# A change to a kernel

A Trainium2 kernel in Tile for eight cores. Each change is traced through the code before it is run; then its result is given, and at the end why.

## The inputs

From the reference program:

~~~python
D_MODEL = 2048
BATCH = 1
SEQ = 256
DEPTH = 1
A_HEADS = 16
A_HEAD_DIM = 128
A_KV_RANK = 256
IDX_HEADS = 16
IDX_DIM = 64
TOPK_MAX = 256
Q_BLOCK = 128
M_HEADS = 8
M_QK_DIM = 128
M_V_DIM = 256
M_CHUNK = 64
N_GROUPS = 4
EXPERTS_PER_GROUP = 4
N_EXPERTS = N_GROUPS * EXPERTS_PER_GROUP
TOP_K_IN_GROUP = 2
EXPERT_FF = 512
PLE_DIM = 256
LN_EPS = 1e-5
DN_ALPHA = (2 * DEPTH) ** 0.25
DN_BETA = (8 * DEPTH) ** -0.25
_SPLITS = (
    ('a_q', A_HEADS * A_HEAD_DIM),
    ('a_ckv', A_KV_RANK),
    ('i_q', IDX_HEADS * IDX_DIM),
    ('i_k', IDX_DIM),
    ('i_w', IDX_HEADS),
    ('m_q', M_HEADS * M_QK_DIM),
    ('m_k', M_HEADS * M_QK_DIM),
    ('m_v', M_HEADS * M_V_DIM),
    ('m_o', M_HEADS * M_V_DIM),
    ('m_i', M_HEADS),
    ('m_f', M_HEADS),
    ('g_a', D_MODEL),
    ('g_m', D_MODEL),
)
IN_WIDTH = sum(n for _, n in _SPLITS)
kernel_name = 'hybrid_dsa_mlstm_hmoe_deepnorm'
F32 = jnp.float32
~~~

The reference program's inputs, by name, type and shape, before any split over the cores:

~~~text
x: bfloat16 [1, 256, 2048]
p: bfloat16 [1, 1, 256, 256]
w_in: bfloat16 [1, 2048, 13664]
kv_norm: bfloat16 [1, 256]
w_ukv: bfloat16 [1, 256, 256]
m_i_bias: bfloat16 [1, 8]
m_f_bias: bfloat16 [1, 8]
w_proj_a: bfloat16 [1, 2048, 2048]
w_proj_m: bfloat16 [1, 2048, 2048]
w_out: bfloat16 [1, 2048, 2048]
ln1_g: bfloat16 [1, 2048]
ln1_b: bfloat16 [1, 2048]
w_grp: bfloat16 [1, 2048, 4]
b_grp: bfloat16 [1, 4]
w_exp: bfloat16 [1, 2048, 16]
b_exp: bfloat16 [1, 16]
w_gate: bfloat16 [1, 16, 2048, 512]
w_up: bfloat16 [1, 16, 2048, 512]
w_down: bfloat16 [1, 16, 512, 2048]
w_ple: bfloat16 [1, 256, 2048]
w_ple_gate: bfloat16 [1, 2048, 2048]
ln2_g: bfloat16 [1, 2048]
ln2_b: bfloat16 [1, 2048]
~~~

## The kernel

This version passes the check below. Parts that the changes do not touch are left out, as marked.

~~~python
import numpy as np
import concourse.bass as bass
import concourse.tile as tile
from concourse import mybir
from concourse.kernels.custom_comms.mesh import (
    tile_mesh_allgather_device,
    tile_mesh_alltoall_device,
)
from concourse.kernels.custom_comms.operand import DstId, remote_transfer
from concourse.kernels.custom_comms.subchip_allgather import plan
from concourse.libnrt import TRN2_NUM_CORES_PER_NODE, PhysicalAddress
BF = mybir.dt.bfloat16
F32 = mybir.dt.float32
I32 = mybir.dt.int32
ALU = mybir.AluOpType
ACT = mybir.ActivationFunctionType
AX = mybir.AxisListType
PE = mybir.EngineType.PE
DVE = mybir.EngineType.DVE
ACTE = mybir.EngineType.Activation
G8 = [list(range(8))]
NEG = -1.0e30
ALPHA = 2.0 ** 0.25
EPS = 1e-5
ALL = ("core_a", "core_b", "hbm")
SLOTS = 128
DEPTH = 768
def input_shard_spec():
    col = (None, None, ALL)
    return {
        "w_proj_a": col,
        "w_proj_m": col,
        "w_out": col,
        "w_ple_gate": col,
        "w_ple": col,
        "w_gate": (None, ALL, None, None),
        "w_up": (None, ALL, None, None),
        "w_down": (None, ALL, None, None),
    }
def kernel(tc, ins, outs):
    nc = tc.nc
    out = outs[0]
    with (
        tc.sbuf_pool(name="wp", bufs=1) as wp,
        tc.sbuf_pool(name="gp", bufs=1) as gp,
        tc.sbuf_pool(name="cp", bufs=1) as cp,
        tc.sbuf_pool(name="sp", bufs=1) as sp,
        tc.psum_pool(name="pp", bufs=1) as pp,
    ):
        pid = nc.sync.partition_id()
        pv = nc.vector.partition_id()
        pt_ = nc.tensor.partition_id()
        pg = nc.gpsimd.partition_id()
        def W():
            return wp.tile([128, 16, 256], BF, name="wt", tag="w", bufs=12)
        def G(shape, name, dt=BF):
            return gp.tile(shape, dt, name=name, tag="g", bufs=3)
        def H(shape, name, dt=BF):
            return gp.tile(shape, dt, name=name, tag="h", bufs=6)
        def PS(shape, dt=F32):
            return pp.tile(shape, dt, name="ps", tag="ps", bufs=8)
        def C(shape, dt, name, tag=None):
            return cp.tile(shape, dt, name=name, tag=tag or name)
        def S(shape, dt, name, tag=None, bufs=1):
            return sp.tile(shape, dt, name=name, tag=tag or name, bufs=bufs)
        mm = nc.tensor.matmul
        streams = iter(f"s{i}" for i in range(32))
        def gather(o, i, pattern, sizes=None):
            tile_mesh_allgather_device(tc, o, i, pattern, sizes, replica_groups=G8, stream=next(streams))
        def exchange(o, i, pattern):
            tile_mesh_alltoall_device(tc, o, i, pattern, replica_groups=G8, stream=next(streams))
        def pair_exchange(dst, src):
            alike = plan(2, 0) == plan(2, 1)
            node = TRN2_NUM_CORES_PER_NODE
            with tc.collective(replica_groups=G8, shared_outs=[dst[:]], sems=2) as cc:
                passed = cc.remote_sem_update_broadcast(cc.sems[1]).ins
                for arm in tc.SwitchCoreId([mybir.EngineType.Pool], n=node if alike else 4 * node):
                    me = plan(2, arm.node_id_4 & 1)[arm.pa.phys]
                    sends = []
                    for to, w in enumerate(me.writes):
                        pa = PhysicalAddress.from_phys(w.dst)
                        sends.append(remote_transfer(dst_ids=[DstId(rid=pa.rid, pnc=pa.pnc)], dma_engine_mask=w.engines,
                                                     remote_sem=cc.sems[0].sem, src=src[:, to, :], dst=dst[:, me.rank, :]))
                    cc.remote_dma_fused(sends)
                cc.wait_inc(cc.sems[0], 16, acquire=[dst[:]])
                cc.wait_inc(cc.sems[1], passed.remote_sem_inc(), acquire=[dst[:]])
        queue = []
        def load(o, i, kb=512, depth=1536):
            ins_ = nc.sync.dma_start(out=o, in_=i)
            ahead = 0
            for name, size in reversed(queue):
                ahead += size
                if ahead + kb > depth:
                    tc.add_manual_dep(ins_.ins, name,
                                      mybir.DependencyInfo(mybir.DependencyClass.Sync, mybir.DependencyReason.DATA),
                                      reason="bounded DMA queue")
                    break
            queue.append((ins_.ins.name, kb))
        def small(o, i, eng=None):
            (eng or nc.sync).dma_start(out=o, in_=i)
        def load2(w, src, depth=1024):
            for q in range(4):
                load(w[:, q * 4:(q + 1) * 4, :], src[:, q * 4:(q + 1) * 4, :], 256, depth)
        def load4(w, src, depth=DEPTH):
            for q in range(8):
                load(w[:, q * 2:(q + 1) * 2, :], src[:, q * 2:(q + 1) * 2, :], 128, depth)
        x = G([128, 2, 2048], "x")
        xsrc = ins["x"][0].rearrange("(t p) d -> p t d", p=128)
        for q in range(4):
            load(x[:, :, q * 512:(q + 1) * 512], xsrc[:, :, q * 512:(q + 1) * 512], 256, 4096)
        win = ins["w_in"][0].rearrange("(k p) c -> p k c", p=128)
        rows = C([32, 128], BF, "rows")
        small(rows[0:16, :], ins["ln1_g"][0].rearrange("(k p) -> k p", p=128), nc.scalar)
        small(rows[16:32, :], ins["ln1_b"][0].rearrange("(k p) -> k p", p=128), nc.scalar)
        mib8 = C([1, 2, 8], BF, "mib8")
        small(mib8[:, 0, :], ins["m_i_bias"][:, :], nc.scalar)
        small(mib8[:, 1, :], ins["m_f_bias"][:, :], nc.scalar)
        waq = W()
        load2(waq, win[:, :, bass.ds(pid * 256, 256)], 4096)
        wkr = C([128, 2, 2, 16], BF, "wkr", "wrg")
        wrow = ins["w_in"][0, bass.ds(pid * 256, 256), :].rearrange("(j p) c -> p j c", p=128)
        small(wkr[:, :, 0, :], wrow[:, :, 3392:3408])
        small(wkr[:, :, 1, :], wrow[:, :, 9552:9568])
        wv = W()
        load2(wv, win[:, :, bass.ds(pid * 256 + 5456, 256)], 4096)
        wciq = W()
        load(wciq[:, :, 0:64], win[:, :, 3328:3392], 512, 4096)
        kvb = C([32, 1], BF, "kvb")
        small(kvb[:], ins["kv_norm"][0, bass.ds(pid * 32, 32)].unsqueeze(1))
        load(wciq[:, :, 64:96], win[:, :, bass.ds(pid * 32 + 2048, 32)], 256, 4096)
        load(wciq[:, :, 128:256], win[:, :, bass.ds(pid * 128 + 2304, 128)], 1024, 4096)
        wo = W()
        load2(wo, win[:, :, bass.ds(pid * 256 + 7504, 256)], 2048)
        wukv = C([128, 2, 256], BF, "wukv", "t_PT")
        wqk = W()
        load2(wqk, win[:, :, bass.ds((pid % 2) * 1024 + (pid // 2) * 256 + 3408, 256)])
        ptk = C([128, 2, 256], BF, "ptk")
        small(ptk[:], ins["p"][0, 0].rearrange("(t p) d -> p t d", t=2))
        wple = C([128, 2, 256], BF, "wple")
        small(wple[:], ins["w_ple"][0].rearrange("(k p) c -> p k c", p=128))
        wga = W()
        load2(wga, win[:, :, bass.ds(pid * 256 + 9568, 256)])
        wrg = C([128, 16, 4], BF, "wrg")
        small(wrg[:], ins["w_grp"][0].rearrange("(p k) c -> p k c", k=16))
        wre = C([128, 16, 16], BF, "wre")
        small(wre[:], ins["w_exp"][0].rearrange("(p k) c -> p k c", k=16))
        gba = C([128, 2, 16], BF, "gba")
        small(gba[:, 0, :], ins["ln1_g"][0].rearrange("(p k) -> p k", k=16))
        small(gba[:, 1, :], ins["ln1_b"][0].rearrange("(p k) -> p k", k=16))
        wgm = W()
        load2(wgm, win[:, :, bass.ds(pid * 256 + 11616, 256)])
        wro = C([128, 2, 20], BF, "wro")
        small(wro[:, :, 0:4], ins["w_grp"][0, bass.ds(pid * 256, 256), :].rearrange("(j p) c -> p j c", p=128))
        small(wro[:, :, 4:20], ins["w_exp"][0, bass.ds(pid * 256, 256), :].rearrange("(j p) c -> p j c", p=128))
        br = C([128, 20], BF, "br")
        small(br[:, 0:4], ins["b_grp"][0].partition_broadcast(128))
        small(br[:, 4:20], ins["b_exp"][0].partition_broadcast(128))
        wpm = W()
        load2(wpm, ins["w_proj_m"][0].rearrange("(k p) c -> p k c", p=128))
        lnc = C([128, 2, 256], BF, "lnc")
        small(lnc[:, 0, :], ins["ln1_g"][0, bass.ds(pid * 256, 256)].partition_broadcast(128))
        small(lnc[:, 1, :], ins["ln1_b"][0, bass.ds(pid * 256, 256)].partition_broadcast(128))
        ln2 = C([8, 2, 256], BF, "ln2")
        small(ln2[:, 0, :], ins["ln2_g"][0].rearrange("(c f) -> c f", c=8))
        small(ln2[:, 1, :], ins["ln2_b"][0].rearrange("(c f) -> c f", c=8))
        wpa = W()
        load2(wpa, ins["w_proj_a"][0].rearrange("(k p) c -> p k c", p=128))
        wout = W()
        load2(wout, ins["w_out"][0].rearrange("(k p) c -> p k c", p=128))
        wpg = W()
        load4(wpg, ins["w_ple_gate"][0].rearrange("(k p) c -> p k c", p=128))
        wgt, wup, wdn = {}, {}, {}
        for e in range(2):
            for hf in range(2):
                wgt[e, hf] = W()
                load4(wgt[e, hf], ins["w_gate"][0, e].rearrange("(k p) f -> p k f", p=128)[:, :, hf * 256:(hf + 1) * 256])
                wup[e, hf] = W()
                load4(wup[e, hf], ins["w_up"][0, e].rearrange("(k p) f -> p k f", p=128)[:, :, hf * 256:(hf + 1) * 256])
        for q in range(4):
            wt = W()
            wdn[q] = wt[:].rearrange("p (j x) b -> p j (x b)", j=8)
            for g in range(2):
                for e in range(2):
                    c = q * 512 + g * 256
                    load(wdn[q][:, e * 4:(e + 1) * 4, g * 256:(g + 1) * 256],
                         ins["w_down"][0, e].rearrange("(j p) d -> p j d", p=128)[:, :, c:c + 256], 256, 1536)
        ones_f = C([128, 256], F32, "ones_f")
        nc.vector.memset(ones_f[:], 1.0)
        warmz = C([128, 256], BF, "warmz")
        nc.vector.memset(warmz[:], 0.0)
        ones_b = C([128, 128], BF, "ones_b")
        nc.vector.memset(ones_b[:], 1.0)
        identf = C([128, 128], F32, "identf")
        nc.gpsimd.affine_select(out=identf[:], in_=ones_f[:, 0:128], compare_op=ALU.is_equal, fill=0.0,
                                base=0, pattern=[[-1, 128]], channel_multiplier=1)
        identb = C([128, 128], BF, "identb")
        nc.vector.tensor_copy(identb[:], identf[:])
        selp = []
        for t in range(2):
            it = S([128, 128], I32, "it", "f1", 6)
            nc.gpsimd.iota(it[:], pattern=[[0, 4], [1, 32]], base=256 - t, channel_multiplier=-2)
            nc.vector.tensor_single_scalar(it[:], it[:], 31, ALU.bitwise_and)
            st = C([128, 128], F32, f"selp{t}")
            nc.vector.tensor_single_scalar(st[:], it[:], 0, ALU.is_equal)
            selp.append(st)
        it8 = S([8, 128], I32, "it8", "f1", 6)
        nc.gpsimd.iota(it8[:], pattern=[[1, 128]], base=128, channel_multiplier=-1)
        nc.vector.tensor_single_scalar(it8[:], it8[:], 7, ALU.bitwise_and)
        sel8 = C([8, 128], BF, "sel8")
        nc.vector.tensor_single_scalar(sel8[:], it8[:], 0, ALU.is_equal)
        bd = C([128, 16, 8], F32, "bd")
        nc.vector.memset(bd[:], 0.125)
        nc.gpsimd.affine_select(out=bd[:], in_=bd[:], compare_op=ALU.is_ge, fill=0.0,
                                base=0, pattern=[[-8, 16], [0, 8]], channel_multiplier=1)
        nc.gpsimd.affine_select(out=bd[:], in_=bd[:], compare_op=ALU.is_ge, fill=0.0,
                                base=7, pattern=[[8, 16], [0, 8]], channel_multiplier=-1)
        cwide = S([128, 480], F32, "cwide", "hm", 2)
        nc.vector.memset(cwide[:], 0.0)
        for b in range(4):
            sl = cwide[b * 32:(b + 1) * 32, :]
            nc.gpsimd.affine_select(out=sl, in_=sl, compare_op=ALU.is_ge, fill=NEG,
                                    base=224, pattern=[[-1, 480]], channel_multiplier=1)
        cbias = C([128, 256], F32, "cbias")
        nc.vector.tensor_copy(cbias[:], cwide[:, bass.ds(224 - pv * 32, 256)])
        tri = C([128, 2, 256], BF, "tri")
        nc.vector.memset(tri[:], 0.0)
        nc.gpsimd.affine_select(out=tri[:], in_=tri[:], compare_op=ALU.is_ge, fill=NEG,
                                base=0, pattern=[[-128, 2], [1, 256]], channel_multiplier=-1)
        mant = C([3, 2], F32, "mant")
        parts, rest = [], np.float32(2.0) ** np.float32(-0.5)
        for _ in range(3):
            hi = np.float32(np.uint32(np.frombuffer(np.float32(rest).tobytes(), np.uint32)[0] & 0xFFFF0000).view(np.float32))
            parts.append(float(hi))
            rest = np.float32(rest - hi)
        assert float(rest) == 0.0
        nc.vector.memset(mant[:, 0:1], parts[2])
        nc.vector.memset(mant[:, 1:2], 0.0)
        for p_, cols in ((1, (parts[1], 0.0)), (0, (parts[0], 1.0))):
            for j_ in range(2):
                nc.gpsimd.affine_select(out=mant[:, j_:j_ + 1], in_=mant[:, j_:j_ + 1], compare_op=ALU.is_gt, fill=cols[j_],
                                        base=-p_, pattern=[[0, 1]], channel_multiplier=1)
        slpf = S([3, 16, 32], BF, "slpf", "gw", 1)
        for h in range(0, 16, 2):
            nc.gpsimd.memset(slpf[:, h:h + 2, :], 2.0 ** -(h // 2))
        slp = C([3, 16, 32], BF, "slp")
        for j_ in range(2):
            nc.vector.tensor_scalar(slp[:, j_::2, :], slpf[:, j_::2, :], mant[:, j_:j_ + 1], 1.0 if j_ == 0 else 0.5, ALU.mult, ALU.mult)
        keyi = S([128, 256], I32, "keyi", "f1", 6)
        nc.gpsimd.iota(keyi[:], pattern=[[1, 256]], base=0, channel_multiplier=0)
        keyr = C([3, 256], BF, "keyr")
        nc.vector.tensor_copy(keyr[:], keyi[0:3, :])
        iota_s = C([128, 256], BF, "iota_s")
        nc.vector.tensor_copy(iota_s[:], keyi[:])
        triu = C([128, 128], BF, "triu")
        nc.gpsimd.affine_select(out=triu[:], in_=ones_f[:, 0:128], compare_op=ALU.is_gt, fill=0.0,
                                base=0, pattern=[[1, 128]], channel_multiplier=-1)
        it4 = S([32, 4], I32, "it4", "f1", 6)
        nc.gpsimd.iota(it4[:], pattern=[[-1, 4]], base=64, channel_multiplier=1)
        nc.vector.tensor_single_scalar(it4[:], it4[:], 3, ALU.bitwise_and)
        sel4 = C([32, 4], F32, "sel4")
        nc.vector.tensor_single_scalar(sel4[:], it4[:], 0, ALU.is_equal)
        oh = C([32, 64], F32, "oh")
        nc.vector.memset(oh[:], 0.0)
        nc.vector.tensor_copy(oh[:, 0:1], sel4[:, 2:3])
        nc.vector.tensor_copy(oh[:, 32:33], sel4[:, 3:4])
        nhalf = C([128, 2], F32, "nhalf")
        nc.vector.memset(nhalf[:], -0.5)
        epsc = C([128, 1], F32, "epsc")
        nc.vector.memset(epsc[:], EPS)
        one1 = C([1, 1], F32, "one1")
        nc.vector.memset(one1[:], 1.0)
        def warm(n):
            if n:
                ps = PS([128, 256])
                for _ in range(n):
                    mm(ps[:], lhsT=warmz[:, 0:128], rhs=warmz[:], start=True, stop=True)
        def table(func):
            t_ = S([1, 1], F32, "tbl", "tbl", 4)
            nc.scalar.activation(t_[:], one1[:], func)
        order = tc.manual_schedule(engines={PE, DVE, ACTE})
        order.__enter__()
        warm(8)
        xT = G([128, 16, 256], "xT")
        for q in range(4):
            pst = PS([128, 4, 2, 128], BF)
            for kk in range(4):
                for t in range(2):
                    nc.tensor.transpose(pst[:, kk, t, :], x[:, t, (q * 4 + kk) * 128:(q * 4 + kk + 1) * 128], identb[:])
            dst = xT[:, q * 4:q * 4 + 4, :].rearrange("p k c -> p (k c)")
            src = pst[:].rearrange("p k t c -> p (k t c)")
            if q % 2 == 0:
                nc.vector.tensor_copy(dst, src)
            else:
                nc.scalar.copy(dst, src)
            warm(2 if q < 3 else 9)
        def projT(w, c0, k0=0, k1=16, ps=None):
            ps = PS([128, 256]) if ps is None else ps
            for k in range(k0, k1):
                mm(ps[:], lhsT=w[:, k, c0:c0 + 128], rhs=xT[:, k, :], start=k == 0, stop=k == 15)
            return ps
        qT = C([128, 2, 256], BF, "qT", "t_qT")
        qps = [projT(waq, h * 128, 0, 8) for h in range(2)]
        for h in range(2):
            projT(waq, h * 128, 8, 16, qps[h])
            nc.scalar.mul(qT[:, h, :], qps[h][:], 128.0 ** -0.5)
        xc = C([128, 2, 256], BF, "xc")
        nc.gpsimd.tensor_copy(xc[:], x[:, :, bass.ds(pg * 256, 256)])
        wkp = C([128, 2, 8, 4], BF, "wkp", "lngf")
        nc.scalar.copy(wkp[:, :, :, 0:2], wkr[:, :, 0, :].rearrange("p j (s f) -> p j s f", f=2))
        nc.scalar.copy(wkp[:, :, :, 2:4], wkr[:, :, 1, :].rearrange("p j (f s) -> p j s f", f=2))
        ps = PS([32, 256])
# ... lines 312 to 327 left out
        ps = PS([128, 256])
# ... lines 329 to 342 left out
        ps = projT(wciq, 128)
# ... lines 344 to 352 left out
        ps = PS([128, 2, 2])
# ... lines 354 to 356 left out
        def othproj(t, k0, k1, ps):
            for k in range(k0, k1):
                mm(ps[:], lhsT=xT[:, k, t * 128:(t + 1) * 128], rhs=wo[:, k, :], start=k == 0, stop=k == 15)
# ... lines 360 to 419 left out
        ps = PS([128, 32], BF)
# ... lines 421 to 433 left out
        def topk(n):
            for _ in range(n):
                m8 = S([128, 8], F32, "m8", bufs=2)
                nc.vector.max(out=m8[:], in_=wk[:])
                nc.vector.match_replace(out=wk[:], in_to_replace=m8[:], in_values=wk[:], imm_value=-3.0e38)
        topk(5)
        ps = projT(wqk, 128)
# ... lines 441 to 444 left out
        ps = PS([128, 2, 128], BF)
# ... lines 446 to 450 left out
        def mixgate(w, ct, tg, k0=0, k1=16, ps=None):
            ps = projT(w, ct * 128, k0, k1, ps)
            if k1 == 16:
                nc.scalar.activation(tg[:, ct, :], ps[:], ACT.Tanh, scale=0.5)
            return ps
        psM = PS([128, 256])
        mm(psM[:], lhsT=ones_f[0:1, 0:128], rhs=nM[:], start=True, stop=True)
# ... lines 458 to 473 left out
        PT = C([128, 2, 256], BF, "PT", "t_PT")
# ... lines 475 to 503 left out
        def logits0(g):
            ps = PS([128, 256])
            mm(ps[:], lhsT=qg[:, g * 4:(g + 1) * 4, :].rearrange("p h i -> p (h i)"), rhs=kT[:].rearrange("p t c -> p (t c)"), start=True, stop=False)
            mm(ps[:], lhsT=slp[:, g * 4:(g + 1) * 4, :].rearrange("p h i -> p (h i)"), rhs=keyr[:], start=False, stop=False)
            lgs[g] = ps
        mxs, prs, sms = {}, {}, {}
        def logits1(g):
            mm(lgs[g][:], lhsT=identb[:], rhs=mb[:], start=False, stop=True)
            mxs[g] = S([128, 1], F32, "mx", bufs=4)
            nc.vector.tensor_reduce(mxs[g][:], lgs[g][:], AX.X, ALU.max, negate=True)
            prs[g] = S([128, 256], F32, "pr", "f1", 6)
            if g % 2 == 0:
                sms[g // 2] = S([128, 2], F32, "sm", bufs=2)
            nc.scalar.activation(prs[g][:], lgs[g][:], ACT.Exp, bias=mxs[g][:], accum_out=sms[g // 2][:, g % 2:g % 2 + 1])
        def norm(g):
            if g % 2 == 0:
                nc.vector.reciprocal(sms[g // 2][:], sms[g // 2][:])
            prbs[g] = S([128, 256], BF, "prb", bufs=6)
            nc.vector.tensor_scalar(prbs[g][:], prs[g][:], sms[g // 2][:, g % 2:g % 2 + 1], None, ALU.mult)
        def flip(g):
            pst = PS([128, 2, 128], BF)
            for t in range(2):
                nc.tensor.transpose(pst[:, t, :], prbs[g][:, t * 128:(t + 1) * 128], identb[:])
            prT = S([128, 2, 128], BF, "prT", "prb", bufs=6)
            nc.scalar.copy(prT[:], pst[:])
            prTs[g] = prT
        def pv_(g):
            ps = PS([128, 128])
            for t in range(2):
                mm(ps[:], lhsT=vtok[:, t, :], rhs=prTs[g][:, t, :], start=t == 0, stop=t == 1)
            nc.vector.tensor_copy(yaT[:, g, :], ps[:])
# ... lines 535 to 537 left out
        ps = PS([128, 2, 256], BF)
# ... lines 539 to 574 left out
        for h in range(2):
# ... lines 576 to 579 left out
            t2 = S([128, 2, 128], F32, "t2", "f1", 6)
            hs = slice(h * 128, (h + 1) * 128)
            nc.vector.scalar_tensor_tensor(t2[:], tga[:, :, hs], 1.0, ps[:], ALU.add, ALU.mult)
            mixT = S([128, 2, 128], BF, "mixT", bufs=2)
            nc.vector.tensor_tensor(mixT[:], t2[:], mtmp[:, :, hs], ALU.add)
            mixg[h] = H([128, 16, 128], "mixg")
            gather(mixg[h][:].rearrange("p (r c) i -> p r (c i)", r=8), mixT[:].rearrange("p c i -> p (c i)"), "R p f -> S p R f")
        ps = PS([2, 256])
        for k in range(16):
            mm(ps[:], lhsT=lngb[:, :, k], rhs=wpg[:, k, :], start=k == 0, stop=k == 15)
        gbw = C([2, 256], F32, "gbw", "t_comb")
        nc.scalar.copy(gbw[:], ps[:])
        gbwb = S([128, 2, 256], F32, "gbwb", "hm", 2)
        def gbcast():
            ps = PS([128, 2, 256])
            for j in range(2):
                mm(ps[:, j, :], lhsT=identf[0:2, j:j + 1].broadcast_to([2, 128]), rhs=gbw[:], start=True, stop=True)
            nc.scalar.copy(gbwb[:], ps[:])
        for k in range(16):
            nc.vector.tensor_scalar(wpg[:, k, :], wpg[:, k, :], lngf[:, 0, k:k + 1], None, ALU.mult)
        ps = PS([128, 40])
        mm(ps[:], lhsT=ones_f[:, 0:128], rhs=gwr[:].rearrange("p j e -> p (j e)"), start=True, stop=True)
# ... lines 602 to 604 left out
        def pflip():
            for k in range(2):
                for t in range(2):
                    nc.tensor.transpose(ptp[:, k, t, :], ptk[:, t, k * 128:(k + 1) * 128], identb[:])
        def pcopy():
            nc.scalar.copy(pT[:], ptp[:].rearrange("p k t c -> p k (t c)"))
        def gbrows():
            ps = PS([128, 2, 256])
            mm(ps[:].rearrange("p a b -> p (a b)"), lhsT=sel8[:], rhs=ln2[:].rearrange("p a b -> p (a b)"), start=True, stop=True)
            nc.scalar.copy(gb[:], ps[:])
        def pleproj():
            for t in range(2):
                ps = PS([128, 256])
                for k in range(2):
                    mm(ps[:], lhsT=pT[:, k, t * 128:(t + 1) * 128], rhs=wple[:, k, :], start=k == 0, stop=k == 1)
                nc.scalar.mul(ple[:, t, :], ps[:], 0.5)
# ... lines 621 to 626 left out
        def oproj(h, k0, k1, ps):
            for k in range(k0, k1):
                mm(ps[:], lhsT=mixg[h][:, k, :], rhs=wout[:, k, :], start=k == 0, stop=k == 15)
        def resid(h, ps):
            nc.vector.scalar_tensor_tensor(u32[:, h, :], xc[:, h, :], 2.0 * ALPHA, ps[:], ALU.mult, ALU.add)
            ub[h] = C([128, 256], BF, f"ub{h}", ("t_ckp", "t_PT")[h])
            nc.scalar.copy(ub[h][:], u32[:, h, :])
            ug[h] = H([128, 8, 256], f"ug{h}")
            gather(ug[h][:], ub[h][:], "R p f -> S p R f")
            us[h] = S([128, 26], F32, f"us{h}")
            nc.vector.bn_stats(us[h][:, 0:6], u32[:, h, :])
        def uflip(h):
            ps = PS([128, 2, 128])
            for j in range(2):
                nc.tensor.transpose(ps[:, j, :], u32[:, h, j * 128:(j + 1) * 128], identf[:])
            uTs[h] = S([128, 2, 128], F32, "uT", "f1", 6)
            nc.vector.tensor_copy(uTs[h][:], ps[:])
        def ulogit(h):
            ps = PS([128, 20])
            for j in range(2):
                mm(ps[:], lhsT=uTs[h][:, j, :], rhs=gwo[:, j, :], start=j == 0, stop=j == 1)
            nc.vector.tensor_copy(us[h][:, 6:26], ps[:])
            usg[h] = S([128, 8, 26], F32, f"usg{h}")
            gather(usg[h][:], us[h][:], "R p f -> S p R f")
# ... lines 651 to 673 left out
        def stats(h):
            nc.vector.bn_aggr(mv1[:, h, :], usg[h][:, :, 0:6])
            nc.vector.tensor_scalar(rs1[:, h:h + 1], mv1[:, h, 1:2], 4.0 * EPS, None, ALU.add)
            nc.gpsimd.tensor_tensor(rs1[:, h:h + 1], rs1[:, h:h + 1], nhalf[:, 0:1], ALU.pow)
            nc.vector.tensor_reduce(lg[:, h, :], usg[h][:, :, 6:26].rearrange("p r e -> p e r"), AX.X, ALU.add)
            nc.vector.scalar_tensor_tensor(lg[:, h, :], cb_[:, 0, :], mv1[:, h, 0:1], lg[:, h, :], ALU.mult, ALU.add)
            nc.vector.scalar_tensor_tensor(nmr[:, h:h + 1], mv1[:, h, 0:1], -1.0, rs1[:, h:h + 1], ALU.mult, ALU.mult)
            nc.vector.scalar_tensor_tensor(lg[:, h, :], lg[:, h, :], rs1[:, h:h + 1], cb_[:, 1, :], ALU.mult, ALU.add)
        def raw(h):
            return ug[h][:]
        def hview(h):
            return hn[:, h, :].rearrange("p (r c) -> p r c", r=8)
        msd = C([128, 2, 2], F32, "msd")
        rsh = C([128, 2], F32, "rsh")
        hps = {}
        def hflip(t):
            for q in range(2):
                hps[t, q] = PS([128, 8, 128], BF)
                for kk in range(8):
                    k = q * 8 + kk
                    nc.tensor.transpose(hps[t, q][:, kk, :], raw(t)[:, k // 2, (k % 2) * 128:(k % 2 + 1) * 128], identb[:])
        def hcopy(t, *qs):
            for q in qs or (0, 1):
                nc.scalar.copy(hT[:, q * 8:(q + 1) * 8, t * 128:(t + 1) * 128], hps[t, q][:])
        def normrows(t):
            nc.vector.tensor_scalar(msd[:, t, 0:1], mv1[:, t, 0:1], -1.0, None, ALU.mult)
            nc.vector.scalar_tensor_tensor(msd[:, t, 1:2], mv1[:, t, 1:2], 4.0 * EPS, rs1[:, t:t + 1], ALU.add, ALU.mult)
            nc.vector.tensor_scalar(rsh[:, t:t + 1], rs1[:, t:t + 1], 0.5, None, ALU.mult)
        res = C([128, 2, 256], BF, "res", "t_ikd")
        pgs = {}
        def plegate(t, k0=0, k1=16):
            if k0 == 0:
                pgs[t] = PS([128, 256])
            for k in range(k0, k1):
                mm(pgs[t][:], lhsT=hT[:, k, t * 128:(t + 1) * 128], rhs=wpg[:, k, :], start=k == 0, stop=k == 15)
        zs = {}
        def plepre(t):
            zs[t] = S([128, 256], F32, "z", "f1", 6)
            nc.vector.scalar_tensor_tensor(zs[t][:], gbwb[:, 0, :], msd[:, t, 0:1], pgs[t][:], ALU.mult, ALU.add)
            nc.vector.scalar_tensor_tensor(zs[t][:], gbwb[:, 1, :], msd[:, t, 1:2], zs[t][:], ALU.mult, ALU.add)
        def plesteps(t):
            plepre(t)
            yield
            th = S([128, 256], F32, "plth", "f1", 6)
            nc.scalar.activation(th[:], zs[t][:], ACT.Tanh, scale=rsh[:, t:t + 1])
            r1 = S([128, 256], F32, "r1", "f1", 6)
            nc.vector.scalar_tensor_tensor(r1[:], u32[:, t, :], mv1[:, t, 0:1], lnc[:, 0, :], ALU.subtract, ALU.mult)
            yield
            nc.vector.scalar_tensor_tensor(r1[:], r1[:], rs1[:, t:t + 1], lnc[:, 1, :], ALU.mult, ALU.add)
            yield
            nc.vector.scalar_tensor_tensor(th[:], th[:], 1.0, ple[:, t, :], ALU.add, ALU.mult)
            yield
            nc.vector.scalar_tensor_tensor(res[:, t, :], r1[:], ALPHA, th[:], ALU.mult, ALU.add)
        hflip(0)
        hcopy(0)
        gbcast()
        stats(0)
        nc.vector.tensor_scalar(hview(0), raw(0), mv1[:, 0, 0:1], rs1[:, 0:1], ALU.subtract, ALU.mult)
        normrows(0)
        hflip(1)
        hcopy(1, 0)
        plegate(0, 0, 12)
        stats(1)
        nc.scalar.activation(hview(1)[:, 4:8, :], raw(1)[:, 4:8, :], ACT.Identity, bias=nmr[:, 1:2], scale=rs1[:, 1:2])
        hcopy(1, 1)
        T2 = lambda n, name: S([128, 2, n], F32, name)
        gm = S([128, 2], F32, "gm")
        nc.vector.tensor_reduce(gm[:], lg[:, :, 0:4], AX.X, ALU.max)
        pen = T2(4, "pen")
        for t in range(2):
            nc.vector.tensor_scalar(pen[:, t, :], lg[:, t, 0:4], gm[:, t:t + 1], NEG, ALU.is_lt, ALU.mult)
        el = T2(16, "el")
        nc.vector.tensor_tensor(el[:].rearrange("p t (g e) -> p t g e", g=4), lg[:, :, 4:20].rearrange("p t (g e) -> p t g e", g=4),
                                pen[:, :, :, None].broadcast_to([128, 2, 4, 4]), ALU.add)
        m8 = S([128, 2, 8], F32, "rm8")
        for t in range(2):
            nc.vector.max(out=m8[:, t, :], in_=el[:, t, :])
        mxo = S([128, 2], F32, "mxo")
        nc.vector.tensor_reduce(mxo[:], el[:, :, bass.ds(pv * 2, 2)], AX.X, ALU.max)
        ownb = S([128, 2], BF, "ownb")
        nc.vector.tensor_tensor(ownb[:], mxo[:], m8[:, :, 1], ALU.is_ge)
        own = S([128, 2], F32, "own")
        nc.vector.tensor_tensor(own[:], mxo[:], m8[:, :, 1], ALU.is_ge)
        pps = PS([128, 4])
        mm(pps[:, 0:1], lhsT=triu[:], rhs=ownb[:, 0:1], start=True, stop=True)
        mm(pps[:, 1:2], lhsT=triu[:], rhs=ownb[:, 1:2], start=True, stop=False)
        mm(pps[:, 1:2], lhsT=ones_b[:], rhs=ownb[:, 0:1], start=False, stop=True)
        mm(pps[:, 2:3], lhsT=ones_b[:], rhs=ownb[:, 0:1], start=True, stop=False)
        mm(pps[:, 2:3], lhsT=ones_b[:], rhs=ownb[:, 1:2], start=False, stop=True)
        nc.vector.tensor_scalar(hview(1)[:, 0:4, :], raw(1)[:, 0:4, :], mv1[:, 1, 0:1], rs1[:, 1:2], ALU.subtract, ALU.mult)
        P = C([128, 2, 128], BF, "P", "selp0")
        for t in range(2):
            nc.vector.tensor_scalar(P[:, t, :], iota_s[:, 0:128], pps[:, t:t + 1], own[:, t:t + 1], ALU.is_equal, ALU.mult)
        cnt = S([128, 2], I32, "cnt")
        nc.vector.tensor_scalar(cnt[:, 0:1], pps[:, 2:3], 1.0, None, ALU.max)
        nc.vector.tensor_scalar(cnt[:, 1:2], pps[:, 2:3], 1.0, 128.0, ALU.max, ALU.min)
        gd = T2(4, "gd")
        nc.vector.tensor_tensor(gd[:], lg[:, :, 0:4], gm[:, :, None].broadcast_to([128, 2, 4]), ALU.subtract)
        ed = T2(16, "ed")
        nc.vector.tensor_tensor(ed[:], el[:], m8[:, :, 0:1].broadcast_to([128, 2, 16]), ALU.subtract)
        sel = T2(16, "sel")
        nc.vector.tensor_tensor(sel[:], el[:], m8[:, :, 1:2].broadcast_to([128, 2, 16]), ALU.is_ge)
        pos = S([128, 4], F32, "pos")
        nc.vector.tensor_copy(pos[:, 0:3], pps[:, 0:3])
        normrows(1)
        eg = T2(4, "eg")
        plegate(0, 12, 16)
        nc.scalar.activation(eg[:], gd[:], ACT.Exp)
        nc.scalar.activation(ed[:], ed[:], ACT.Exp)
        hTs = H([128, 16, 128], "hTs")
        def gather_tokens(sel_, outT):
            for q in range(8):
                ps = PS([128, 2, 128])
                for kk in range(2):
                    k = q * 2 + kk
                    for t in range(2):
                        mm(ps[:, kk, :], lhsT=hn[:, t, k * 128:(k + 1) * 128], rhs=sel_[:, t, :], start=t == 0, stop=t == 1)
                for kk in range(2):
                    k = q * 2 + kk
                    if q in (0, 2, 4, 6):
                        nc.vector.tensor_scalar(outT[:, k, :], ps[:, kk, :], lngf[:, 0, k:k + 1], lngf[:, 1, k:k + 1], ALU.mult, ALU.add)
                    else:
                        nc.scalar.activation(outT[:, k, :], ps[:, kk, :], ACT.Identity, bias=lngf[:, 1, k:k + 1], scale=lngf[:, 0, k:k + 1])
        chl = S([128, 2, 2, 2], BF, "chl")
        def combine():
            nc.vector.tensor_tensor(ed[:], ed[:], sel[:], ALU.mult)
            sg = S([128, 2], F32, "sg")
            nc.vector.tensor_reduce(sg[:], eg[:], AX.X, ALU.add)
            ss = S([128, 2], F32, "ss")
            nc.vector.tensor_reduce(ss[:], ed[:], AX.X, ALU.add)
            nc.vector.tensor_tensor(ss[:], ss[:], sg[:], ALU.mult)
            nc.vector.reciprocal(ss[:], ss[:])
            cown = T2(2, "cown")
            nc.vector.tensor_tensor(cown[:], ed[:, :, bass.ds(pv * 2, 2)], ss[:, :, None].broadcast_to([128, 2, 2]), ALU.mult)
            nc.vector.tensor_copy(chl[:, 0], cown[:])
            nc.vector.tensor_tensor(chl[:, 1], cown[:], chl[:, 0], ALU.subtract)
        gather_tokens(P, hTs)
        table(ACT.Silu)
        nlen = nc.values_load(cnt[0:1, 1:2], engines=[PE], min_val=1, max_val=128)
        shp = nc.tensor.shape_register(0)
        nc.tensor.move_shape([shp], [[(1, nlen)]])
        cbc = C([128, 2, 128], F32, "cbc")
        def weights(sel_):
            ps = PS([128, 2, 128])
            for e in range(2):
                n = 0
                for v in range(2):
                    for t in range(2):
                        mm(ps[:, e, :], lhsT=chl[:, v, t, e:e + 1].broadcast_to([128, 128]), rhs=sel_[:, t, :], start=n == 0, stop=n == 3)
                        n += 1
            nc.scalar.copy(cbc[:], ps[:])
        PsT = C([128, 2, 128], BF, "PsT", "selp1")
        def unselect(sel_, dst):
            ps = PS([128, 2, 128], BF)
            for t in range(2):
                nc.tensor.transpose(ps[:, t, :], sel_[:, t, :], identb[:])
            nc.scalar.copy(dst[:], ps[:])
        he = C([128, 2, 4, 128], BF, "he", "t_he")
        def gateup(e, ft, shape=None, after=None):
            c0 = (ft % 2) * 128
            ps = PS([128, 2, 128])
            for i, w in enumerate((wgt[e, ft // 2], wup[e, ft // 2])):
                for k in range(16):
                    o, r = ps[:, i, :], hTs[:, k, :]
                    if shape is not None and k:
                        o, r = o.shape_from_register(shape), r.shape_from_register(shape)
                    mm(o, lhsT=w[:, k, c0:c0 + 128], rhs=r, start=k == 0, stop=k == 15)
            if after is not None:
                after()
            sl = S([128, 128], F32, "sl", "f1", 6)
            nc.scalar.activation(sl[:], ps[:, 0, :], ACT.Silu)
            s2 = S([128, 128], F32, "s2", "f1", 6)
            nc.vector.tensor_tensor(s2[:], sl[:], cbc[:, e, :], ALU.mult)
            nc.vector.tensor_tensor(he[:, e, ft, :], s2[:], ps[:, 1, :], ALU.mult)
        def gateup_rows():
            ps = PS([128, 2])
            for i in range(4):
                mm(ps[:], lhsT=P[:, i % 2, :], rhs=chl[:, i // 2, i % 2, :], start=i == 0, stop=i == 3)
            cw = S([128, 2], F32, "cown2")
            nc.vector.tensor_copy(cw[:], ps[:])
            for e in range(2):
                for hf in range(2):
                    ps = PS([128, 2, 256])
                    for i, w in enumerate((wgt[e, hf], wup[e, hf])):
                        for k in range(16):
                            mm(ps[:, i, :], lhsT=hTs[:, k, :], rhs=w[:, k, :], start=k == 0, stop=k == 15)
                    sl = S([128, 256], F32, "sl2", "f1", 6)
                    nc.scalar.activation(sl[:], ps[:, 0, :], ACT.Silu)
                    hr = S([128, 256], BF, "hr", "mixT", bufs=2)
                    nc.vector.scalar_tensor_tensor(hr[:], ps[:, 1, :], cw[:, e:e + 1], sl[:], ALU.mult, ALU.mult)
                    pf = PS([128, 2, 128], BF)
                    for b in range(2):
                        nc.tensor.transpose(pf[:, b, :], hr[:, b * 128:(b + 1) * 128], identb[:])
                    nc.scalar.copy(he[:, e, hf * 2:hf * 2 + 2, :], pf[:])
        def head_of_pass():
            combine()
            unselect(P, PsT)
            weights(P)
        plegate(1, 0, 11)
        gateup(0, 0, shp, head_of_pass)
        gateup(0, 1, shp)
        for _ in plesteps(0):
            pass
        total = nc.values_load(cnt[0:1, 0:1], engines=[PE, DVE, ACTE], min_val=1, max_val=256)
        gateup(0, 2, shp)
        gateup(0, 3, shp)
        gateup(1, 0, shp)
        gateup(1, 1, shp)
        gateup(1, 2, shp)
        gateup(1, 3, shp)
        plegate(1, 11, 16)
        posort = H([128, 2048], "posort")
        po = [H([128, 2048], f"po{t}") for t in range(2)]
        fin = [H([128, 8, 256], f"fin{t}") for t in range(2)]
        def down_flip(g):
            accs = [PS([128, 128]) for _ in range(2)]
            for e in range(2):
                for b in range(2):
                    for ft in range(4):
                        o, r = accs[b][:], he[:, e, ft, :]
                        if e or ft:
                            o, r = o.shape_from_register(shp), r.shape_from_register(shp)
                        c = (g % 2) * 256 + b * 128
                        mm(o, lhsT=wdn[g // 2][:, e * 4 + ft, c:c + 128], rhs=r, start=e == 0 and ft == 0, stop=e == 1 and ft == 3)
            pT_ = S([128, 2, 128], BF, "poT", "mixT", bufs=2)
            nc.scalar.copy(pT_[:, 0, :], accs[0][:])
            nc.vector.tensor_copy(pT_[:, 1, :], accs[1][:])
            return pT_
        def flip_back(g, pT_):
            ps = PS([128, 2, 128], BF)
            for b in range(2):
                nc.tensor.transpose(ps[:, b, :], pT_[:, b, :], identb[:])
            (nc.scalar.copy if g % 2 else nc.vector.tensor_copy)(posort[:, g * 256:(g + 1) * 256], ps[:].rearrange("p b c -> p (b c)"))
        def down_rows(c0, n):
            q = c0 // 512
            acc = PS([128, n])
            for j in range(8):
                mm(acc[:], lhsT=he[:, j // 4, j % 4, :], rhs=wdn[q][:, j, c0 % 512:c0 % 512 + n], start=j == 0, stop=j == 7)
            (nc.scalar.copy if c0 % 1024 < 512 else nc.vector.tensor_copy)(posort[:, c0:c0 + n], acc[:])
        def unsort(c0, n, psel, add=False):
            for t in range(2):
                cs = slice(c0, c0 + n)
                ps = PS([128, n])
                mm(ps[:], lhsT=psel[:, t, :], rhs=posort[:, cs], start=True, stop=not add)
                if add:
                    mm(ps[:], lhsT=identb[:], rhs=po[t][:, cs], start=False, stop=True)
                if add or t == 0:
                    nc.scalar.copy(po[t][:, cs], ps[:])
                else:
                    nc.vector.tensor_copy(po[t][:, cs], ps[:])
        def addres(t):
            nc.vector.tensor_tensor(po[t][:, bass.ds(pv * 256, 256)], po[t][:, bass.ds(pv * 256, 256)], res[:, t, :], ALU.add)
        def send(t):
            exchange(fin[t][:], po[t][:].rearrange("p (j c) -> p j c", j=8), "R (S p) j c -> S (p j) R c")
        turned = None
        steps = plesteps(1)
        for g in range(7):
            now = down_flip(g)
            next(steps, None)
            if g:
                flip_back(g - 1, turned)
            if g >= 3 and g % 2:
                unsort((g - 3) * 256, 512, PsT)
            turned = now
        flip_back(6, turned)
        unsort(1024, 512, PsT)
        unsort(1536, 256, PsT)
        down_rows(1792, 256)
        unsort(1792, 256, PsT)
        addres(0)
        addres(1)
        with tc.If(total > SLOTS):
            for t in range(2):
                nc.vector.tensor_scalar(P[:, t, :], iota_s[:, 128:256], pos[:, t:t + 1], own[:, t:t + 1], ALU.is_equal, ALU.mult)
            gather_tokens(P, hTs)
            unselect(P, PsT)
            gateup_rows()
            for q in range(4):
                down_rows(q * 512, 512)
                unsort(q * 512, 512, PsT, True)
        send(0)
        send(1)
        table(ACT.Sqrt)
        warm(0)
        og = G([128, 2, 8, 256], "og")
        fps, sq, pst_, nv, ty = {}, {}, {}, {}, {}
        def accum(h, r0=0, r1=8):
            if r0 == 0:
                fps[h] = PS([128, 256])
            for r in range(r0, r1):
                mm(fps[h][:], lhsT=identb[:], rhs=fin[h][:, r, :], start=r == 0, stop=r == 7)
        def moments(h):
            st = S([128, 6], F32, "st", bufs=2)
            nc.vector.bn_stats(st[:], fps[h][:])
            sq[h] = S([128, 2], F32, "sq", bufs=2)
            nc.vector.bn_aggr(sq[h][:], st[:])
            nc.vector.scalar_tensor_tensor(sq[h][:, 1:2], sq[h][:, 0:1], sq[h][:, 0:1], sq[h][:, 1:2], ALU.mult, ALU.add)
        def rowstats(h):
            pst_[h] = PS([128, 2])
            mm(pst_[h][:], lhsT=bd[:].rearrange("p a b -> p (a b)"), rhs=sq[h][:], start=True, stop=True)
        def centre(h):
            mu, ex2 = pst_[h][:, 0:1], pst_[h][:, 1:2]
            nv[h] = S([128, 1], F32, "nv", bufs=2)
            nc.vector.tensor_scalar(nv[h][:], mu, mu, ex2, ALU.mult, ALU.subtract)
            nc.scalar.activation(nv[h][:], nv[h][:], ACT.Sqrt, scale=-1.0, bias=epsc[:])
            ty[h] = S([128, 256], F32, "y", "f1", 6)
            nc.vector.scalar_tensor_tensor(ty[h][:], fps[h][:], mu, gb[:, 0, :], ALU.subtract, ALU.mult)
        def finish_(h):
            nc.vector.reciprocal(nv[h][:], nv[h][:])
            yb = S([128, 256], BF, "yb", "mixT", bufs=2)
            nc.vector.scalar_tensor_tensor(yb[:], ty[h][:], nv[h][:], gb[:, 1, :], ALU.mult, ALU.add)
            gather(og[:, h], yb[:], "R p f -> S p R f")
            nc.sync.dma_start(out=out[0, h * 128:(h + 1) * 128, :].rearrange("t d -> (t d)").rearrange("(r p f) -> p r f", r=8, p=128), in_=og[:, h])
        accum(0)
        moments(0)
        accum(1, 0, 3)
        rowstats(0)
        accum(1, 3, 8)
        centre(0)
        finish_(0)
# ... lines 994 to 999 left out
~~~

## The check

Each version is built for the chip and then run in the instruction-level simulator with its race detector on. The run must end, and the outputs must be finite and agree with the reference within bounds. A version can fail by a data race, a semaphore race, a deadlock, NaN or inf, wrong values, a read of memory that it has not written, or a refusal by the build. The simulator fills memory that was never written with NaN and refuses most reads of bytes that still belong to an earlier tile. Tile gives a tile its slot at its first write; tiles of one tag take their slots in the order in which the code first writes them, while other ready work may be reordered; a deadlock over slots is found when the kernel is built.

## Change 1, to the kernel above

~~~diff
--- before.py
+++ after.py
@@ -51,8 +51,16 @@
         pv = nc.vector.partition_id()
         pt_ = nc.tensor.partition_id()
         pg = nc.gpsimd.partition_id()
+        def W2():
+            return wp.tile([128, 8192], BF, name="wt", tag="w", bufs=5)
+        halves = []
         def W():
-            return wp.tile([128, 16, 256], BF, name="wt", tag="w", bufs=12)
+            if not halves:
+                t = W2()
+                halves.extend(t[:, i * 4096:(i + 1) * 4096].rearrange("p (k c) -> p k c", k=16) for i in range(2))
+            return halves.pop(0)
+        def W1():
+            return wp.tile([128, 16, 256], BF, name="wt", tag="w1", bufs=2)[:]
         def G(shape, name, dt=BF):
             return gp.tile(shape, dt, name=name, tag="g", bufs=3)
         def H(shape, name, dt=BF):
@@ -167,18 +175,17 @@
         load2(wpa, ins["w_proj_a"][0].rearrange("(k p) c -> p k c", p=128))
         wout = W()
         load2(wout, ins["w_out"][0].rearrange("(k p) c -> p k c", p=128))
-        wpg = W()
+        wpg = W1()
         load4(wpg, ins["w_ple_gate"][0].rearrange("(k p) c -> p k c", p=128))
         wgt, wup, wdn = {}, {}, {}
         for e in range(2):
+            wgt[e], wup[e] = (W2()[:].rearrange("p (k f) -> p k f", k=16) for _ in range(2))
             for hf in range(2):
-                wgt[e, hf] = W()
-                load4(wgt[e, hf], ins["w_gate"][0, e].rearrange("(k p) f -> p k f", p=128)[:, :, hf * 256:(hf + 1) * 256])
-                wup[e, hf] = W()
-                load4(wup[e, hf], ins["w_up"][0, e].rearrange("(k p) f -> p k f", p=128)[:, :, hf * 256:(hf + 1) * 256])
+                for w, src in ((wgt[e], "w_gate"), (wup[e], "w_up")):
+                    fs = slice(hf * 256, (hf + 1) * 256)
+                    load4(w[:, :, fs], ins[src][0, e].rearrange("(k p) f -> p k f", p=128)[:, :, fs])
         for q in range(4):
-            wt = W()
-            wdn[q] = wt[:].rearrange("p (j x) b -> p j (x b)", j=8)
+            wdn[q] = (W1() if q > 1 else W()).rearrange("p (j x) b -> p j (x b)", j=8)
             for g in range(2):
                 for e in range(2):
                     c = q * 512 + g * 256
@@ -830,9 +837,9 @@
             nc.scalar.copy(dst[:], ps[:])
         he = C([128, 2, 4, 128], BF, "he", "t_he")
         def gateup(e, ft, shape=None, after=None):
-            c0 = (ft % 2) * 128
+            c0 = ft * 128
             ps = PS([128, 2, 128])
-            for i, w in enumerate((wgt[e, ft // 2], wup[e, ft // 2])):
+            for i, w in enumerate((wgt[e], wup[e])):
                 for k in range(16):
                     o, r = ps[:, i, :], hTs[:, k, :]
                     if shape is not None and k:
@@ -852,15 +859,16 @@
             cw = S([128, 2], F32, "cown2")
             nc.vector.tensor_copy(cw[:], ps[:])
             for e in range(2):
+                pg, pu = PS([128, 512]), PS([128, 512])
+                for ps, w in ((pg, wgt[e]), (pu, wup[e])):
+                    for k in range(16):
+                        mm(ps[:], lhsT=hTs[:, k, :], rhs=w[:, k, :], start=k == 0, stop=k == 15)
                 for hf in range(2):
-                    ps = PS([128, 2, 256])
-                    for i, w in enumerate((wgt[e, hf], wup[e, hf])):
-                        for k in range(16):
-                            mm(ps[:, i, :], lhsT=hTs[:, k, :], rhs=w[:, k, :], start=k == 0, stop=k == 15)
+                    fs = slice(hf * 256, (hf + 1) * 256)
                     sl = S([128, 256], F32, "sl2", "f1", 6)
-                    nc.scalar.activation(sl[:], ps[:, 0, :], ACT.Silu)
+                    nc.scalar.activation(sl[:], pg[:, fs], ACT.Silu)
                     hr = S([128, 256], BF, "hr", "mixT", bufs=2)
-                    nc.vector.scalar_tensor_tensor(hr[:], ps[:, 1, :], cw[:, e:e + 1], sl[:], ALU.mult, ALU.mult)
+                    nc.vector.scalar_tensor_tensor(hr[:], pu[:, fs], cw[:, e:e + 1], sl[:], ALU.mult, ALU.mult)
                     pf = PS([128, 2, 128], BF)
                     for b in range(2):
                         nc.tensor.transpose(pf[:, b, :], hr[:, b * 128:(b + 1) * 128], identb[:])
~~~

### Trace

**Step 1. The hunks in order.**
- Hunk 1: `W()` becomes a dealer of two 4096-column views of one `[128, 8192]` tile, tag "w", `bufs=5`. `W1()` is a new tag "w1", `[128, 16, 256]`, `bufs=2`, and it returns a view.
- Hunk 2: `wpg` moves to "w1". `wgt[e]` and `wup[e]` become whole `W2` tiles seen as `[128, 16, 512]`, loaded in two column halves. `wdn[0]` and `wdn[1]` use `W()`; `wdn[2]` and `wdn[3]` use `W1()`.
- Hunk 3: in `gateup`, `c0 = ft * 128`, and the weight key is `e` alone.
- Hunk 4: `gateup_rows` uses two PSUM tiles `pg`, `pu` of `[128, 512]` per expert instead of one `[128, 2, 256]` per half.

**Step 2. SBUF space.** Before: 12 × 16 × 256 × 2 bytes = 12 × 8192 = 98304 bytes per partition. After: 5 × 8192 × 2 = 81920, plus 2 × 8192 = 16384, which gives 98304. The pool is the same size to the byte, so the Trainium skill's limit of about 208 KiB per partition is approached no closer than before.

**Step 3. Who gets which half?** The `W()` calls in order are `waq`, `wv`, `wciq`, `wo`, `wqk`, `wga`, `wgm`, `wpm`, `wpa`, `wout`: ten calls. The first call finds `halves` empty, makes tile 1, appends two views and pops `[0:4096]`; `wv` pops `[4096:8192]`. The middle trip `wqk` makes tile 3 and `wga` takes its second half. The last, `wpa`, makes tile 5 and `wout` empties the list. Then `wgt[0]`, `wup[0]`, `wgt[1]`, `wup[1]` are tiles 6 to 9. `wdn[0]` finds the list empty, makes tile 10, and `wdn[1]` takes its second half. No half is dealt twice and none is stranded.

**Step 4. Views in place of tiles.** Could a later line need a tile object? `load2(w, ...)` slices `w[:, q * 4:(q + 1) * 4, :]`; `projT` slices `w[:, k, c0:c0 + 128]`; the in-place scaling uses `wpg[:, k, :]`. Each works on a view, and the old `wdn[q]` was already a view. `.rearrange("p (j x) b -> p j (x b)", j=8)` on `[128, 16, 256]` gives x = 2 and rows of 512 contiguous elements, in a `W()` half and in a `W1()` tile alike. The uses of `wv`, `wciq`, `wo`, `wga`, `wgm`, `wpm` and `wpa` in omitted lines cannot be checked.

**Step 5. Can tag "w" deadlock on slots?** Tiles 1 to 5 take the five slots. Tile 6 (`wgt[0]`) needs a release, the earliest being tile 1 after the last reads of both `waq` and `wv`. Tile 7 follows `wciq`/`wo`, tile 8 `wqk`/`wga`, tile 9 `wgm`/`wpm`, tile 10 `wpa`/`wout`. A cycle would need one of those readers to wait for `wgt`, `wup` or `wdn`. The last visible reader of the ten is `oproj`, which reads `wout` and feeds `resid`, the gathers, `hT` and `hTs`. The first reader of `wgt` is `gateup(0, 0, shp, head_of_pass)`, after `gather_tokens(P, hTs)`. Hence every reader of tiles 1 to 5 that is printed precedes, in PE's manual order, any consumer of tiles 6 to 10.

First-write order: `wgt[e]` and `wup[e]` are created together, and the `hf = 0` loop writes `wgt[e]` before `wup[e]`. `wdn[1]` adds no first write. That order agrees with the creation order.

**Step 6. Can tag "w1" deadlock?** `wpg` takes slot one and `wdn[2]` slot two at once. `wdn[3]` needs `wpg` released, whose last reader is `plegate(1, 11, 16)`. That stands before `down_flip(0)`, and it needs `hT` and `wpg` only. The first `wdn[3]` reader is `down_flip(6)`, since 6 // 2 = 3. No cycle closes. The old rotation of twelve had 23 tiles, so its `wdn[3]` likewise came twelve after `wpg`; the wait is not new in kind.

**Step 7. The manual load dependencies.** `load` walks `reversed(queue)` and depends only on earlier loads, so these edges point backward. `load4` issues eight loads of size 128 against 768; `wdn` loads are 256 against 1536. The number and order of calls match the old loop: gate half 0, up half 0, gate half 1, up half 1. Suppose the first `wgt[0]` load is held on tile 1: the loads of all ten early weights and of `wpg` precede it, so the held load starves none of their readers.

**Step 8. The weight bytes.** `load4(w[:, :, fs], ...)` with hf = 0 writes columns 0:256 of every k: q = 0 covers k 0,1; q = 7 covers k 14,15. With hf = 1 it writes 256:512. All of `[128, 16, 512]` is written before use. The view's partition stays dim 0, with later steps of 512 and 1 inside an 8192-element row, so the skill's rule on SBUF that partitions come from dim 0 alone is kept.

In `gateup`, ft = 0 reads 0:128, ft = 2 reads 256:384, ft = 3 reads 384:512. The old key (ft // 2, (ft % 2) × 128) named the same columns. The reads of ft 0 and 1 touch only half 0, and Tile orders them behind those loads as tracked writes of the same tile.

**Step 9. `gateup_rows`.** `pg` as a local name hides the outer gpsimd id; the only visible outer use is in `xc`, and the assignment makes it local to this function. Each of `pg` and `pu` is 512 × 4 = 2048 bytes: one bank exactly, and the Trainium skill's PSUM page allows a matmul of 512 fp32 columns in one bank. The group is k = 0 with `start`, k = 15 with `stop`, alone in its bank, so no second `start` clears its bits. The moving `w[:, k, :]` is 128 × 512 bf16, within the limit.

Readers: `activation` reads `pg[:, fs]`; `scalar_tensor_tensor` has `pu[:, fs]` as its only PSUM tensor, with `cw` and `sl` in SBUF, and a bf16 output in SBUF. `he` blocks hf × 2 and hf × 2 + 1 receive columns hf × 256 onward, as before.

**Step 10. PSUM slots inside the If.** Per expert the live set is `pg`, `pu` and up to two `pf`; for e = 1, two new accumulators can overlap the old two. `pf` is freed by the ScalarE copy, and `pg`/`pu` by the hf = 1 reads. In PE order, both accumulators' matmuls precede the `pf` transposes of that expert. Earlier tiles (`pgs[1]`, `pps`, `unsort` outputs) have readers already written before the If; `fps` comes after it. Eight slots rotate without a cycle, and distinct tiles occupy distinct banks, so ACT on `pg` and DVE on `pu` do not meet.

**Step 11. Weighing.** No printed line yields a fault. The riskiest new access is the write of `wgt[0]` over the slot shared by `waq` and `wv`: it is closed by one release per tile that depends on every accessor of both views, and by the ordering of Step 5. What remains uncertain is the omitted readers of the halves and the build's slot schedule. The forecast is that the version passes.

Verdict before the run: it passes the check (chance of passing: 88 in 100).

### Result

The version passed the check.

## Why change 1 passed

A near version deadlocked:

~~~text
concourse.bass_interp.DeadlockException: Deadlock detected!
Tile wt_292 (needed by I-293, InstDMACopy from kernel.py::97) is waiting for a slot of tag 'w' of pool 'wp' (bufs=5); all of that tag's slots are held by wt_210, wt_211, wt_244, wt_245, wt_278.
If the tiles on a line above must be live at the same time, raise bufs= for their tag or give some of them another tag.
Core 0, ins I-2228, InstMatmult from kernel.py::905 deadlocked waiting for instruction I-293, InstDMACopy from kernel.py::97 to complete in instruction I-2228
Core 0, ins I-2229, InstMatmult from kernel.py::905 deadlocked waiting for instruction I-293, InstDMACopy from kernel.py::97 to complete in instruction I-2229
[cut]
~~~

From that version to this one:

~~~diff
--- before.py
+++ after.py
@@ -186,5 +186,5 @@
                     load4(w[:, :, fs], ins[src][0, e].rearrange("(k p) f -> p k f", p=128)[:, :, fs])
         for q in range(4):
-            wdn[q] = (W1() if q == 2 else W()).rearrange("p (j x) b -> p j (x b)", j=8)
+            wdn[q] = (W1() if q > 1 else W()).rearrange("p (j x) b -> p j (x b)", j=8)
             for g in range(2):
                 for e in range(2):
~~~

The place most easily broken is where `wdn[3]` gets its bytes. `gateup_rows` reads both `wgt` and both `wup`, and `down_rows(q * 512, 512)` inside `with tc.If(total > SLOTS):` reads all four `wdn`, so none of these weights is free before that block. They fill seven slots: four whole tiles and one pair (`wdn[0]`, `wdn[1]`) in tag "w" with `bufs=5`, and `wdn[2]`, `wdn[3]` in "w1" with `bufs=2`. `W1() if q > 1 else W()` makes exactly that split. The "w1" slot for `wdn[3]` comes from `wpg`, whose last reader, `plegate(1, 11, 16)`, precedes `down_flip(0)`.

In the near version, `W1() if q == 2 else W()` sent `wdn[3]` to `W()`. With `halves` empty, that made an eleventh "w" tile, likely `wt_292`; the five named holders are likely the four gate/up tiles and the `wdn[0]`/`wdn[1]` pair. Its load waits for a release that needs readers inside the If, while `down_flip(6)`, likely the matmuls of `I-2228`, comes earlier in PE's manual order and waits for that load.

The deciding rule, from the message and the code: tiles of one tag that must be live together may not exceed `bufs`. The deadlock was found while building, so no program reached a chip.

The trace in hindsight. The forecast was right. Steps 3 and 6 decided it: ten "w" tiles, with `wdn[0]` and `wdn[1]` paired in the tenth, and `wdn[3]` taking the slot of `wpg` once `plegate(1, 11, 16)` is done. 

Step 5 treats only the release of tiles 1 to 5. It does not say that tiles 6 to 10 stay held into the If, so that an eleventh "w" tile could not start. Its claim that the early readers come first rests partly on left-out lines, since the calls of `oproj` and `resid` are not printed. The pass settles that doubt for the build, and step 4's doubt about the omitted uses of the views.

To carry over. When a change packs weights into fewer, larger slots under several tags, count for each tag the tiles that later readers keep live together, those inside a trailing `tc.If` included, and check that each new tile's slot is freed by a reader placed before that tile's first consumer.
